# A change to a kernel

A Trainium2 kernel in raw Bass. Each change is traced through the code before it is run; then its result is given, and at the end why.

## The inputs

From the reference program:

~~~python
D_MODEL = 1024
BATCH = 1
SEQ = 256
DEPTH = 2
DEC_BATCH = 8
DEC_SEQ = 8
PAST_LEN = 2048
PAGE_SIZE = 128
A_HEADS = 8
A_HEAD_DIM = 64
A_WIDTH = A_HEADS * A_HEAD_DIM
DECAY_LORA = 64
AAA_LORA = 64
GATE_LORA = 128
A_PROJ = 3 * A_WIDTH + DECAY_LORA + AAA_LORA + GATE_LORA
B_BLOCKS = 8
B_WIDTH = 512
B_BLOCK = B_WIDTH // B_BLOCKS
CONV_W = 4
LRU_C = 8.0
C_HEADS = 4
C_KDIM = 128
C_VDIM = 128
C_KWIDTH = C_HEADS * C_KDIM
C_WIDTH = C_HEADS * C_VDIM
CHUNK = 64
N_IN = A_PROJ + 2 * B_WIDTH + 2 * C_KWIDTH + 2 * C_WIDTH + 3 * D_MODEL
D_FF = 2816
RMS_EPS = 1e-6
GN_EPS = 64e-5
kernel_name = 'hybrid_rwkv7_rglru_hgrn2_decode_step'
~~~

The reference program's inputs, by name, type and shape:

~~~text
x_prompt: float32 [1, 256, 1024]
x_sample: float32 [8, 8, 1024]
state_rwkv: float32 [2, 8, 8, 64, 64]
state_shift: float32 [2, 8, 1792]
state_lru: float32 [2, 8, 512]
state_conv: float32 [2, 8, 3, 512]
state_hgrn: float32 [2, 8, 4, 128, 128]
ffn1_pre_g: float32 [2, 1024]
ffn1_post_g: float32 [2, 1024]
ffn1_wg: float32 [2, 1024, 2816]
ffn1_wu: float32 [2, 1024, 2816]
ffn1_wd: float32 [2, 2816, 1024]
mix_pre_g: float32 [2, 1024]
mix_post_g: float32 [2, 1024]
w_in: float32 [2, 1024, 7936]
rwkv_mu: float32 [2, 1792]
rwkv_w0: float32 [2, 512]
rwkv_w2: float32 [2, 64, 512]
rwkv_a0: float32 [2, 512]
rwkv_a2: float32 [2, 64, 512]
rwkv_g2: float32 [2, 128, 512]
rwkv_k_k: float32 [2, 512]
rwkv_k_a: float32 [2, 512]
rwkv_r_k: float32 [2, 8, 64]
rwkv_ln_g: float32 [2, 512]
rwkv_ln_b: float32 [2, 512]
lru_conv_w: float32 [2, 4, 512]
lru_conv_b: float32 [2, 512]
lru_wa: float32 [2, 8, 64, 64]
lru_ba: float32 [2, 512]
lru_wx: float32 [2, 8, 64, 64]
lru_bx: float32 [2, 512]
lru_lam: float32 [2, 512]
hgrn_lb_logits: float32 [2, 512]
hgrn_norm_g: float32 [2, 512]
proj_a: float32 [2, 512, 1024]
proj_b: float32 [2, 512, 1024]
proj_c: float32 [2, 512, 1024]
w_out: float32 [2, 1024, 1024]
ffn2_pre_g: float32 [2, 1024]
ffn2_post_g: float32 [2, 1024]
ffn2_wg: float32 [2, 1024, 2816]
ffn2_wu: float32 [2, 1024, 2816]
ffn2_wd: float32 [2, 2816, 1024]
~~~

## The kernel

This version passes the check below. Parts that the changes do not touch are left out, as marked.

~~~python
from contextlib import ExitStack
import numpy as np
import concourse.bass as bass
from concourse import mybir
F32 = mybir.dt.float32
F32R = mybir.dt.float32r
U32 = mybir.dt.uint32
ALU = mybir.AluOpType
ACT = mybir.ActivationFunctionType
AX = mybir.AxisListType
P = 128
D = 1024
KD = D // P
L = 2
TP = 256
NB = 8
TS = 8
T = TP + NB * TS
DFF = 2816
KF = DFF // P
CH = 64
NCH = T // CH
HP = 4
BLK = 2048
EPS = 1e-6
GN_EPS = 64e-5
EM05 = float(np.exp(-0.5))
B_F1, B_A, B_B, B_C, B_G0, B_G1, B_PROJ, B_OUT, B_F2, NBLK = 0, 34, 42, 46, 54, 58, 66, 72, 76, 110
NFF = 2 * (B_A - B_F1)
Q_F1, Q_A, Q_B, Q_C, Q_G0, Q_G1, Q_PROJ, Q_OUT, Q_F2, NPAIR = 0, 26, 32, 36, 44, 48, 56, 68, 72, 98
A_ORDER = (0, 2, 4, 1, 3, 5)
def mixer_order():
    low_rank = [B_A + 6, B_A + 7]
    a = [B_A + i for i in A_ORDER]
    turns = [b for p in range(HP) for b in (B_C + 2 * p, B_C + 2 * p + 1, B_B + p)]
# ... lines 36 to 41 stand in the diff
        return B_A + h, 0
    h0, b = (H_A, B_A + 2) if h < H_PROJ else (H_PROJ, B_PROJ)
    return b + (h - h0) // 2, (h - h0) % 2
def last_half(j):
    if j < B_A + 2:
        return j - B_A
    return H_A + 2 * (j - B_A - 2) + 1 if j < B_B else H_PROJ + 2 * (j - B_PROJ) + 1
def half_homes():
    first = [("P0", "P3"), ("P1", "P4"), ("P2", "P5"), ("H0", "SS")]
    last = [("WB0", "LO"), ("WB1", "SS"), ("WA0", "U0"), ("WA1", "U1")]
# ... lines 52 to 66 left out
def constants():
# ... lines 68 to 71 left out
    parts = {
# ... lines 73 to 94 left out
def trunk(nc, xT, wstream, smallw, params, logits, consts, st_shift, st_rwkv, st_lru, st_conv, st_hgrn,
          yT, o_shift, o_rwkv, o_lru, o_conv, o_hgrn):
    ctx = ExitStack()
    with ctx:
        def sb(name, *shape):
            return ctx.enter_context(nc.sbuf_tensor(name, [P, *shape], F32))
        def shared(name, *shape, views=(), whole=()):
            with ExitStack() as before:
                split = [before.enter_context(nc.sbuf_tensor(n, [P, *s], F32R)) for n, s in views]
            for n, s in whole:
# ... lines 105 to 111 stand in the diff
        def const(name, *shape):
            a, w = CONST_AT[name]
            v = cst[:, a:a + w]
# ... lines 115 to 124 left out
        raw, parts = zip(*[shared(f"raw{i}", BLK, views=[(f"parts{i}", (BLK,))]) for i in range(2)])
# ... lines 126 to 131 left out
        lbc = sb("lbc", 2, 4)
        E = sb("E", 5, NCH, P)
        YE = sb("YE", NCH, P)
        epst = sb("epst", 3)
# ... lines 136 to 160 left out
        gate, pbc, oa, lo = ov[:, 0:24, :], ov[:, 24:48, :], ov[:, 48:52, :], ov[:, 52:64, :]
        ob, oc = pbc[:, 0:4, :], pbc[:, 8:12, :]
        pa = gate[:, 0:14, :]
        logd, cum, cumm, kk0, kp, bb, gam, igam, gamm = (gate[:, 14 + i, :] for i in range(9))
        gate_in = gate[:, 23, :]
        xs, dd = pair[:, 0:3, :], pair[:, 3:6, :]
        kksq, rkr, nrm = (dd[:, i, :] for i in range(3))
# ... lines 168 to 181 left out
        hq, hf, hk = xs[:, 0, :], xs[:, 1, :], xs[:, 2, :]
        pre, suf, gzs = dd[:, 0, :], dd[:, 1, :], dd[:, 2, :]
        qp, ks, att, sgq, sgf, sgz, osb, osq = (ho[:, i, :] for i in range(8))
        qps = qp, zs[:, :, :].rearrange("p c s -> p (c s)")[:, T:2 * T]
        kss = ks, ktok[:, :, :].rearrange("p c s -> p (c s)")[:, T:2 * T]
# ... lines 187 to 195 left out
        xc, lr, li, la = gate[:, 8:12, :], sq[:, 4:8, :], ho[:, 0:4, :], ho[:, 4:8, :]
# ... lines 197 to 219 left out
        dps = ctx.enter_context(nc.psum_tensor("dps", [P, 4, 512], F32))
# ... lines 221 to 236 left out
        S = {n: sem(n) for n in names}
        x_loaded = [sem(f"x_loaded{j}") for j in range(4)]
        w_loaded = [sem("w_loaded0"), sem("w_loaded1")]
        pre_loaded, pre_hi, pre_lo, pre_stored, turn_loaded, low_loaded = (
# ... lines 241 to 255 left out
        def tile_at(t, i):
            return t[:, i, :] if isinstance(i, int) else t[:, bass.ds(i, 1), :].rearrange("p a t -> p (a t)")
        def wait_block(eng, l, f, j):
            eng.wait_ge(S["block_done"], l * NFF + (j + (B_A * f + 3)))
        def wait_half(eng, l, h):
            eng.wait_ge(S["half_done"], l * NHALF + (h + 1))
        def wait_full(eng, l, j):
            eng.wait_ge(S["full_done"], l * (B_PROJ - B_G0) + (j - B_G0 + 1))
        def wait_turn(eng, l, g):
            eng.wait_ge(S["turn_done"], l * NTURN + (g + 1))
# ... lines 266 to 268 left out
        def product_at(li, c, n=1):
# ... lines 270 to 273 left out
        def _(sp):
            sp.dma_start(cst[:, 0:2 * P], consts[:, 0:2 * P]).then_inc(S["ones_loaded"], 16)
            for j in range(4):
                sp.dma_start(x[:, 2 * j:2 * j + 2, :], xT[:, 2 * j:2 * j + 2, :]).then_inc(x_loaded[j], 16)
# ... lines 278 to 280 left out
            def raw_free(l, j):
                if j < B_A + 2:
                    sp.wait_ge(S["lo_ready"], l * NFF + (j + 1))
                elif j < B_B + 2 or j >= B_PROJ + 2:
                    sp.wait_ge(S["half_lo"], l * NHALF + (last_half(j - 2) + 1))
                else:
                    wait_full(sp, l, j - 2)
            for l in range(L):
                if l == 0:
                    for s in range(2):
                        load(0, 0, 0, s)
                    sp.dma_start(cst[:, 2 * P:NCONST], consts[:, 2 * P:NCONST]).then_inc(S["const_loaded"], 16)
                with sp.Fori(1 - l, B_A // 2) as i:
                    for s in range(2):
                        sp.wait_ge(S["lo_ready"], l * NFF + i * 2 + (s + 1))
                        load(l, i, 0, s)
                order = mixer_order()
                for j in range(B_A, B_B):
                    s = j % 2
                    raw_free(l, j)
                    load(l, 0, order[j - B_A] - s, s)
# ... lines 302 to 321 stand in the diff
                    if j == B_G0 + 1:
                        sp.wait_ge(S["x_spilled"], l * 16 + 16)
                        sp.dma_start(x[:, :, :], yT).then_inc(S["x_back"], 16)
                with sp.Fori(0, B_A // 2 - 1) as i:
                    for s in range(2):
                        sp.wait_ge(S["lo_ready"], l * NFF + i * 2 + (B_A + 2 + s + 1))
                        load(l, i, B_F2 + 2, s)
            for j in range(4):
                sp.wait_ge(S["x_new"], 3 * L * 4 + j + 1)
                sp.dma_start(yT[:, 2 * j:2 * j + 2, :], x[:, 2 * j:2 * j + 2, :]).then_inc(S["y_stored"], 16)
            sp.wait_ge(S["y_stored"], 64)
        @block.gpsimd
# ... lines 334 to 339 stand in the diff
                pool.sem_inc(S[free], 1)
            def lay(t, l):
                return t[bass.ds(l, 1)]
            for l in range(L):
# ... lines 344 to 347 left out
                    .then_inc(S["shift_loaded"], 16)
                pool.dma_start(lru_in[:, :, :], lay(st_lru, l).rearrange("a p k n -> (a p) k n"))\
# ... lines 350 to 359 stand in the diff
                            pool.dma_start(pre_raw[h], wstream[l * NBLK + order[q], :, 1024 * h:1024 * h + 1024])\
                                .then_inc(pre_loaded[h], 16)
                        if q:
                            pool.dma_start(split_store[g, :, :], pre_high[h].bitcast(F32)).then_inc(pre_stored[h], 16)
                    for h in range(2):
                        if q:
                            pool.wait_ge(pre_stored[h], (l * len(order) + q) * 16)
                            pool.sem_inc(S["presplit"], 1)
# ... lines 368 to 395 left out
                for p in range(4):
                    n = l * 4 + p
                    pool.wait_ge(S["oc_ready"], n + 1)
# ... lines 399 to 407 left out
            pool.wait_ge(S["shift_stored"], 16 * L)
            pool.wait_ge(S["lru_stored"], 32 * L)
            pool.wait_ge(S["ss_stored"], 32 * HP * L)
            pool.wait_ge(S["hs_stored"], 32 * 4 * L)
        @block.tensor
        def _(pe):
            pe.sem_inc(S["block_done"], 2)
            pe.wait_ge(S["ones_loaded"], 16)
            def block_in(l, half, s):
                pe.wait_ge(w_loaded[s], landed(l, half))
            def pair_wait(l, qhalf, s):
                pe.wait_ge(pair_free[s], l * (NPAIR // 2) + qhalf + 1)
            def product(out, h, k, n0, src, first, last):
                wh, wl = split_half(h)
                hi, lo_ = src
# ... lines 423 to 442 left out
            def half_tiles(l, h):
                j, c = half_block(h)
                pe.wait_ge(S["half_lo"], l * NHALF + (h + 1))
                if c == 0:
                    pair_wait(l, (Q_A + j - B_A - 2) // 2, j % 2)
# ... lines 448 to 469 left out
            def turn_pieces(l, p):
                done = [0]
                def some(n):
                    for i in range(done[0], done[0] + n):
                        j, part, c, k = i // 16, i // 8 % 2, i // 4 % 2, i // 8 % 2 * 4 + i % 4
# ... lines 475 to 486 stand in the diff
                        if i % 8 == 7:
                            m.then_inc(S["turn_done"], 1)
# ... lines 489 to 493 left out
            def pre_sum(l, idx, j):
                pe.wait_ge(S["sq_ready"], l * 24 + (4 * idx + j + 1))
                for k in (2 * j, 2 * j + 1):
                    m = pe.matmul(mx[:, 3, 0:T], ones, u[:, k, :], start=k == 0, stop=k == KD - 1,
                                  skip_group_check=True)
# ... lines 499 to 516 left out
            def split_tiles(s, kt, hi, lo_, half, first=True, last=True, k0=0, norm=None, ends=None):
                wh, wl = (v[s][:, 0:kt * 256].rearrange("p (k n) -> p k n", k=kt) for v in (whi, wlo))
                order = [(c, k, 0) for c in range(2) for k in range(kt)]
                if norm:
                    order = [(c, k, 0) for k in range(2) for c in range(2)]
                    order += [(c, k, j) for j in range(1, 4) for c in range(2) for k in (2 * j, 2 * j + 1)]
                for c, k, j in order:
# ... lines 524 to 529 left out
                    for i, (w, v) in enumerate(((wh, hi), (wh, lo_), (wl, hi))):
                        m = pe.matmul(dps[:, 2 * half + c, 0:T], w[:, k, c * P:(c + 1) * P], v[:, k0 + k, :],
                                      start=first and k == 0 and i == 0, stop=last and k == kt - 1 and i == 2,
                                      skip_group_check=True)
# ... lines 534 to 539 left out
            def ffn(l, b, q, f):
                def split_in(i, j):
                    pe.wait_ge(S["lo_ready"], l * NFF + i * 2 + (B_A * f + j + 3))
# ... lines 543 to 551 left out
                for j in range(12):
                    half, part = j // 3, j % 3
                    pe.wait_ge(S["lo_ready"], l * NFF + (B_A * f + KF + j + 3))
                    if part == 0:
                        pair_wait(l, (q + KF + half) // 2, half % 2)
                    pe.wait_ge(S["h_ready"], l * 22 + (11 * f + 1 + (4, 8, 11)[part]))
# ... lines 558 to 560 left out
            def key_sums(l, p):
                n = l * HP + p
                pe.wait_ge(S["kksq_ready"], n + 1)
                pe.matmul(mx[:, 3, 0:T], blk, kksq, start=True, stop=True).then_inc(S["kn_done"], 1)
# ... lines 565 to 572 left out
            def attention(l, p, chunks_):
                n = l * HP + p
                for c in chunks_:
                    if c >= 2:
                        pe.wait_ge(S["abq_ready"], n * 5 + (c - 1))
                    pe.matmul(mx[:, c % 2, 0:256], E[:, 2, c, :], E[:, 0:2, c, :], start=True, stop=True,
                              skip_group_check=True)
                    pe.matmul(mx[:, c % 2, 256:512], E[:, 3, c, :], E[:, 0:2, c, :], start=False, stop=True,
                              skip_group_check=True).then_inc(S["abq_done"], 1)
            def rwkv_pair(l, p, more, gate_part=None):
                n = l * HP + p
                dense_part = turn_pieces(l, p)
# ... lines 585 to 597 left out
                m.then_inc(S["tok_done"], 1)
                pe.wait_ge(S["ao_ready"], n * 6 + 1)
                pe.wait_ge(S["tok_ready"], n * 3 + 2)
# ... lines 601 to 613 stand in the diff
                    pe.wait_ge(S["tinv_ready"], n * 5 + li)
                    if li == 2:
                        pe.wait_ge(S["tinvt_ready"], n * 5 + 1)
# ... lines 617 to 696 left out
                dense_part(3)
                if more:
                    attention(l, p + 1, (2, 3))
                dense_part(3)
                if more:
                    attention(l, p + 1, (4,))
            def hgrn_head(l, p):
# ... lines 704 to 710 stand in the diff
                m.then_inc(S["ht_done"], 1)
                dense_part(3)
                pe.wait_ge(S["hq_ready"], n + 1)
                for a, b in SPAN:
                    m = pe.matmul(mx[0:b - a, 0, a:b], hk[:, a:b], hq[:, a:b], start=True, stop=True)
                m.then_inc(S["att_done"], 1)
                for li in range(7):
                    dense_part(2 if li in (4, 5, 6) else 1)
                    pe.wait_ge(S["qk_ready"], n * 7 + (li + 1))
# ... lines 720 to 756 left out
            for l in range(L):
# ... lines 758 to 761 left out
                def low_rank(kind):
# ... lines 763 to 767 left out
                    a, b, which = ((0, CH, 0), (CH, P, 0), (0, P, 1))[kind]
# ... lines 769 to 805 left out
                for h in range(H_PROJ, H_OUT):
                    br, s, part = (h - H_PROJ) // 4, (h - H_PROJ) // 2 % 2, h % 2
# ... lines 808 to 810 left out
                    pair_wait(l, (Q_PROJ + 4 * br + 2 * s) // 2, part)
# ... lines 812 to 827 left out
                for h in range(H_OUT + 2, NHALF):
# ... lines 829 to 832 left out
                    for k in range(KD):
                        if h == NHALF - 1 and k == 0:
                            added_sum(l, 3)
                        elif h == NHALF - 1 and k == KD - 1:
                            next_sum(l, 3)
                        m = product(dps[:, 2 * (j % 2) + c, 0:T], h, k, 0, (merged_hi, merged_lo), k == 0, k == KD - 1)
                    m.then_inc(S["half_done"], 1)
                post_sum(l, 3)
                ffn(l, B_F2, Q_F2, 1)
        @block.scalar
# ... lines 843 to 849 stand in the diff
            def high_input(l, name, j, ready=None):
                m = fn(uh[:, 2 * j, :], x[:, 2 * j, :], ACT.Copy, scale=gain(l, name, 2 * j))
# ... lines 852 to 855 left out
                fn(uh[:, 2 * j + 1, :], x[:, 2 * j + 1, :], ACT.Copy, scale=gain(l, name, 2 * j + 1))\
# ... lines 857 to 867 left out
            def read_squared(l, s, k, name):
# ... lines 869 to 871 left out
                fn(ho[:, k + 1, :], src[:, 1, :], ACT.Copy, scale=gain(l, name, k + 1)).then_inc(pair_free[s], 1)
# ... lines 873 to 880 left out
            def split_hi(l, i, j, s, f):
                act.wait_ge(w_loaded[s], i * 16 + landed(l, ((B_F1, B_F2)[f] + j) // 2))
                wait_block(act, l, f, i * 2 + (j - 2))
                fn(whi[s][:, :], raw[s][:, :], ACT.Copy).then_inc(S["hi_ready"], 1)
            def read_pair(l, j, s, dst, f, n=2):
                if j < B_B:
                    wait_half(act, l, last_half(j))
                elif j < B_G0:
                    wait_turn(act, l, 2 * (j - B_B) + 1)
                else:
                    wait_full(act, l, j)
# ... lines 892 to 910 stand in the diff
                        wait_block(act, l, f, KF + j)
                        read_squared(l, j // 3 % 2, j // 3 * 2, post)
                    if j < 10:
                        split_hi(l, 0, KF + j + 2, j % 2, f)
                    if f == 0 and j == 1:
                        presplit_hi(l, KF // 2)
# ... lines 917 to 923 left out
                wait_block(act, l, f, KF + 11)
# ... lines 925 to 935 left out
            def high(l, h):
                j, c = half_block(h)
# ... lines 938 to 944 stand in the diff
                    wait_block(act, l, 0, B_A - 1)
                elif h == H_PROJ:
# ... lines 947 to 951 left out
                fn(split_half(h)[0], full_half(h), ACT.Copy).then_inc(S["half_hi"], 1)
            def key_square(n):
                act.wait_ge(S["kk0_ready"], n + 1)
                fn(kksq, kk0, ACT.Square).then_inc(S["kksq_ready"], 1)
# ... lines 956 to 958 left out
            def decays(n):
# ... lines 960 to 962 left out
                fn(gamm, cumm, ACT.Exp).then_inc(S["gam_ready"], 1)
                for h in range(2):
                    r = slice(CH * h, CH * h + CH)
                    m = fn(E[r, 4, :, r], chunks(xs[r, 2, :]), ACT.Copy)
                m.then_inc(S["ve_ready"], 1)
            def read_turn(l, p, i):
# ... lines 969 to 976 stand in the diff
                fn(btok[:, :, :], chunks(mx23[:, 0:640]), ACT.Copy).then_inc(S["tok_ready"], 1)
                act.wait_ge(S["tok_done"], n * 3 + 2)
                fn(ktok[:, :, :], chunks(mx01[:, 0:640]), ACT.Copy).then_inc(S["tok_ready"], 1)
                act.wait_ge(S["tok_done"], n * 3 + 3)
                fn(vtok[:, :, :], chunks(mx[:, 2, 0:T]), ACT.Copy).then_inc(S["tok_ready"], 1)
# ... lines 982 to 1003 left out
                fn(y_, mx[:, 3, 0:T], ACT.Copy).then_inc(S["yt_ready"], 1)
# ... lines 1005 to 1007 left out
                fn(sd, mx[:, 3, 0:T], ACT.Sqrt, scale=1.0 / CH, bias=epst[:, 1:2]).then_inc(S["sd_ready"], 1)
# ... lines 1009 to 1011 left out
            def head_functions(l, p):
                for dst, t in ((sgq, 8), (sgf, 12), (sgz, 20)):
                    fn(dst, tile_at(pbc, p + t), ACT.Sigmoid)
                fn(hv, tile_at(pbc, p + 16), ACT.Copy).then_inc(S["hsig_ready"], 1)
            def hgrn_head(l, p, more):
                n = l * 4 + p
                act.wait_ge(S["ht_done"], n * 2 + 1)
# ... lines 1019 to 1025 stand in the diff
                    fn(branch_hi[p], src[:, :, :], ACT.Copy).then_inc(S["branch_hi"], 1)
                act.wait_ge(S["ht_done"], n * 2 + 2)
                fn(kt3[:, 0:2, :], mx[:, 3, 0:2 * P].rearrange("p (c v) -> p c v", c=2), ACT.Copy)
                fn(kt3[0:CH, 2, :], mx[0:CH, 3, 2 * P:3 * P], ACT.Copy).then_inc(S["ht_ready"], 1)
                act.wait_ge(S["o_done"], n + 1)
                fn(osb, mx[:, 3, 0:T], ACT.Copy)
                fn(osq, mx[:, 3, 0:T], ACT.Square).then_inc(S["osq_ready"], 1)
                act.wait_ge(S["om_done"], n + 1)
                fn(hrt, mx[:, 2, 0:T], ACT.Sqrt, scale=1.0 / P, bias=epst[:, 0:1]).then_inc(S["osd_ready"], 1)
# ... lines 1035 to 1042 left out
            for l in range(L):
# ... lines 1044 to 1056 left out
                act.wait_ge(S["zero_ready"], 4)
# ... lines 1058 to 1081 left out
                def high_normed(i):
                    act.wait_ge((S["u_half"], S["u_full"])[i], l + 1)
                    act.wait_ge(S["x_spilled"], l * 16 + 16)
                    fn(nh[:, 4 * i:4 * i + 4, :], u[:, 4 * i:4 * i + 4, :], ACT.Copy).then_inc(S["nh_ready"], 1)
# ... lines 1086 to 1121 left out
                fn(lge, pbc[:, 4:8, :], ACT.Gelu_apprx_tanh).then_inc(S["gelu_ready"], 1)
# ... lines 1123 to 1129 left out
                for h in range(H_PROJ + 2, H_OUT + 4):
                    if h < H_OUT + 3:
                        high(l, h)
                    if h == H_PROJ + 5:
                        act.wait_ge(S["oc_ready"], l * 4 + 5)
                        fn(branch_hi[2], oc[:, :, :], ACT.Copy).then_inc(S["branch_hi"], 1)
                    if h >= H_OUT:
                        k = 2 * (h - H_OUT)
                        act.wait_ge(S["merged_ready"], l * 4 + (h - H_OUT + 1))
                        fn(merged_hi[:, k:k + 2, :], merged[:, k:k + 2, :], ACT.Copy).then_inc(S["merged_hi"], 1)
# ... lines 1140 to 1157 left out
        def _(dve):
            def tt(out, a, b, op):
                return nc.vector.tensor_tensor(out, a, b, op)
            def mul(out, a, b):
                return nc.vector.tensor_tensor(out, a, b, ALU.mult)
            def stt(out, in0, scalar, in1, op0, op1):
                return nc.vector.scalar_tensor_tensor(out=out, in0=in0, scalar=scalar, in1=in1, op0=op0, op1=op1)
            def ts(out, in0, s1, op0, s2=None, op1=None):
                if op1 is None:
                    return nc.vector.tensor_scalar(out, in0, s1, None, op0)
                return nc.vector.tensor_scalar(out, in0, s1, s2, op0, op1)
            fence = dve.drain
            dve.sem_inc(S["x_new"], 4)
            dve.sem_inc(S["lo_ready"], 2)
            dve.sem_inc(S["h_ready"], 1)
            dve.sem_inc(S["oa_ready"], 1)
# ... lines 1174 to 1181 stand in the diff
            fence()
            for i in range(L):
                m = tt(lgt[:, i, :], lg[:, i, :], lgt[:, 2, :], ALU.subtract)
            m.then_inc(S["lgexp_in"], 1)
            def lower_bounds():
                dve.wait_ge(S["lgexp_out"], 1)
                tt(lgt[:, 0, :], lgt[:, 2, :], lgt[:, 3, :], ALU.add)
# ... lines 1189 to 1196 left out
            def low_half(l, h):
                hi, lo_ = split_half(h)
# ... lines 1199 to 1205 left out
                tt(lo_, full_half(h), hi.bitcast(F32), ALU.subtract).then_inc(S["half_lo"], 1)
# ... lines 1207 to 1212 left out
            def low_input(l, n, name, j, rest=None):
                def low(k):
                    return stt(ul[:, k, :], x[:, k, :], gain(l, name, k), uh[:, k, :].bitcast(F32), ALU.mult, ALU.subtract)
                if j == 0:
                    dve.wait_ge(S["uh_first"], l * 3 + (n + 1))
                    low(0).then_inc(S["u_first"], 1)
# ... lines 1219 to 1224 left out
                low(2 * j + 1).then_inc(S["u_ready"], 1)
# ... lines 1226 to 1254 left out
                        renew(slice(2 * j + 2, 2 * j + 4)).then_inc(S["x_new"], 1)
            def split_lo(l, f, i, j, s):
                dve.wait_ge(S["hi_ready"], l * NFF + i * 2 + (B_A * f + j + 1))
# ... lines 1258 to 1274 stand in the diff
                    mul(h32, dps[:, 2:4, 0:T], gs[:, :, :]).then_inc(pair_free[1], 1)
                    fence()
                    times_scale(h32, h32)
                    fence()
                    nc.vector.tensor_copy(tiles_at(hfh, i * 2, 2), h32)
                    fence()
# ... lines 1281 to 1286 stand in the diff
                    split_lo(l, f, 0, KF + j, j % 2)
                    if f == 0 and j == 3:
                        presplit_lo(l, KF // 2)
# ... lines 1290 to 1322 left out
            def half(kind, h, a, b):
                r = slice(CH * h, CH * h + CH)
                return mul(E[r, kind, :, r], chunks(a[r, :]), chunks(b[r, :]))
            r_, k_, v_ = (xs[:, i, :] for i in range(3))
            def prepare(l, p, step):
# ... lines 1328 to 1331 left out
                elif step == 1:
                    token_shift(l, pa, 0, 3, p, parts=(1,))
                    fence()
                    mul(kk0, k_, pcol("rwkv_k_k", p).to_broadcast([P, T])).then_inc(S["kk0_ready"], 1)
# ... lines 1336 to 1342 left out
                elif step == 3:
                    tt(cumm, cum, logd, ALU.subtract).then_inc(S["cumm_ready"], 1)
                    stt(rkr, r_, pcol("rwkv_r_k", p), kp, ALU.mult, ALU.mult).then_inc(S["rkr_ready"], 1)
                elif step == 4:
                    dve.wait_ge(S["rk_done"], n + 1)
                    mul(tile_at(oa, p), mx[:, 3 if p else 1, 0:T], v_).then_inc(S["rkv_ready"], 1)
# ... lines 1349 to 1358 left out
            def masks(l, p, chunks_):
                n = l * HP + p
                for c in chunks_:
                    dve.wait_ge(S["abq_done"], n * 5 + (c + 1))
                    mask = mask_p if c < NCH - 1 else mask_s
                    mul(abq[:, c, :, :].rearrange("p (a k) s -> p a (k s)", a=2),
                        mx[:, c % 2, :].rearrange("p (a m) -> p a m", a=2),
                        mask.unsqueeze(1).to_broadcast([P, 2, 2 * P])).then_inc(S["abq_ready"], 1)
            def rwkv_pair(l, p, more):
# ... lines 1368 to 1417 left out
                for c in range(NCH - 1):
                    g = gchunk[:, c:c + 1]
                    dve.wait_ge(S["p_done"], n * 4 + (c + 1))
                    ts(pn[:, :], mx[:, 0, 0:CH], -1.0, ALU.mult).then_inc(S["pn_ready"], 1)
# ... lines 1422 to 1430 left out
                    else:
                        ts(st[:, 1, :], mx[:, 3, 0:CH], g, ALU.mult).then_inc(S["s_ready"], 1)
# ... lines 1433 to 1442 left out
                maskb = mask_b.unsqueeze(2).to_broadcast([P, NB, CH])
                def own_stream(src):
                    mul(tmpb, streams(src), maskb)
                    fence()
                    nc.vector.tensor_reduce(ps1[:, :], tmpb.rearrange("p b v -> p v b"), AX.X, ALU.add)
                    fence()
                dve.wait_ge(S["sp_done"], n + 1)
# ... lines 1450 to 1463 stand in the diff
                    r = slice(CH * h, CH * h + CH)
                    m = tt(YE[r, NCH - 1, r], mx[r, 3, 0:CH], ps1[r, :], ALU.add)
                m.then_inc(S["ye4_ready"], 1)
                dve.wait_ge(S["sst_done"], n + 1)
                tt(ssn[:, :, :], ss[:, :, :], streams(mx[:, 0, :]), ALU.add)
                fence()
                mul(ssn[:, :, :], ssn[:, :, :], gstream[:, :].unsqueeze(2).to_broadcast([P, NB, CH]))\
# ... lines 1471 to 1476 left out
                stt(dev, mx[:, 2, 0:T], -1.0 / CH, y_, ALU.mult, ALU.add).then_inc(S["dev_ready"], 1)
# ... lines 1478 to 1490 left out
                mul(tile_at(oa, p), dev, tile_at(lo, p + 8)).then_inc(S["oa_ready"], 1)
# ... lines 1492 to 1518 left out
            def rglru(l):
# ... lines 1520 to 1528 left out
                stt(lb_, lb_, 1.0, lth, ALU.add, ALU.mult).then_inc(S["b2_ready"], 1)
# ... lines 1530 to 1547 left out
                mul(ob, lr, lge).then_inc(S["ob_ready"], 1)
                nc.vector.tensor_copy(lbc[:, 1, :], tile_at(lbt, l))
                fence()
                ts(lbc[:, 0, :], lbc[:, 1, :], -1.0, ALU.mult, 1.0, ALU.add)
                fence()
            def low_branch(l, br):
# ... lines 1554 to 1570 stand in the diff
                                              mask.unsqueeze(1).to_broadcast([P, 2, P]),
# ... lines 1572 to 1597 stand in the diff
                        mul(qps[1], hq, pre)
                    dve.wait_ge(S["att_done"], n * 8 + (li + 2))
                    keep(level[:, li, :], (li + 1) % 2, li < 3)
# ... lines 1601 to 1603 left out
                mul(hvb[0:CH, :, :], vt3[0:CH, 2, :].unsqueeze(1).to_broadcast([CH, NB, P]),
                    mask_b[0:CH, :].unsqueeze(2).to_broadcast([CH, NB, P])).then_inc(S["hb_ready"], 1)
                glast = pre[:, TP:T].rearrange("p (b t) -> p b t", b=NB)[:, :, TS - 1:TS]
                dve.wait_ge(S["hs_loaded"], n * 16 + 16)
                mul(hsn[:, :, :], hs[:, :, :], glast.to_broadcast([P, NB, P]))
                dve.wait_ge(S["hst1_done"], n + 1)
                nc.vector.tensor_copy(hst[:, 0, :], mx[:, 2, 0:P])
                fence()
                stt(hst[:, 1, :], hst[:, 0, :], pre[:, TP - 1:TP], mx[:, 2, P:2 * P], ALU.mult, ALU.add)\
# ... lines 1613 to 1618 stand in the diff
                nc.vector.reciprocal(hrs, hrt)
                fence()
                mul(osb, osb, hrs)
                fence()
                stt(tile_at(oc, p), osb, pcol("hgrn_norm_g", p), gzs, ALU.mult, ALU.mult).then_inc(S["oc_ready"], 1)
                fence()
            for l in range(L):
                nc.vector.tensor_copy(prm[:, :], tile_at(prm_all, l)).then_inc(S["prm_ready"], 1)
# ... lines 1627 to 1631 left out
                if l == 0:
                    dve.wait_ge(S["const_loaded"], 16)
                    dve.wait_ge(S["zero_ready"], 4)
# ... lines 1635 to 1643 left out
                def read_a(i):
                    t, s = 2 * A_ORDER[i], i % 2
                    wait_half(dve, l, last_half(B_A + 2 + i))
                    return times_scale(pa[:, t:t + 2, :], dps[:, 2 * s:2 * s + 2, 0:T]).then_inc(pair_free[s], 1)
# ... lines 1648 to 1659 left out
                ts(spc[:, 5, :], spc[:, 3, :], 8.0, ALU.mult).then_inc(S["lam_ready"], 1)
# ... lines 1661 to 1712 left out
                for h in range(H_PROJ, H_OUT):
                    br, i, part = (h - H_PROJ) // 4, (h - H_PROJ) % 4, h % 2
# ... lines 1715 to 1754 left out
def weight_blocks(w, k_parts, width, l):
    w = w[l].reshape(w.shape[1] // P, P, w.shape[2])
    out = []
    for c in range(0, w.shape[2], width):
        k = 0
        for kt in k_parts:
            part = np.moveaxis(w[k:k + kt, :, c:c + width], 0, 1).reshape(P, -1)
# ... lines 1762 to 1769 left out
    I = {k: np.asarray(v) for k, v in inputs.items()}
# ... lines 1771 to 1826 left out
~~~

## The check

Each version is built for the chip and then run in the instruction-level simulator with its race detector on. The run must end, and the outputs must be finite and agree with the reference within bounds. A version can fail by a data race, a semaphore race, a deadlock, NaN or inf, wrong values, a read of memory that it has not written, or a refusal by the build. The simulator fills memory that was never written with NaN and refuses most reads of bytes that still belong to an earlier tile.

## Change 1, to the kernel above

~~~diff
--- before.py
+++ after.py
@@ -36,6 +36,7 @@
     return low_rank + a + turns
 H_A, H_PROJ, H_OUT, NHALF = 2, 14, 26, 34
 NTURN = 2 * (B_G0 - B_B)
+NSPLIT = NTURN - 2
 NLOAD = (NBLK - (B_G0 - B_B)) // 2
 def half_block(h):
     if h < H_A:
@@ -105,7 +106,7 @@
                 with ExitStack() as before:
                     split.append(before.enter_context(nc.sbuf_tensor(n, [P, *s], F32R)))
             return sb(name, *shape), *split
-        split_store = nc.dram_tensor("split_store", (L * NTURN, P, 1024), F32).ap()
+        split_store = nc.dram_tensor("split_store", (L * NSPLIT, P, 1024), F32).ap()
         def sem(name):
             return ctx.enter_context(nc.semaphore(name))
         cst = sb("cst", NCONST)
@@ -302,20 +303,23 @@
                     if j == B_A + 3:
                         sp.wait_ge(S["x_new"], l * 12 + 8)
                         sp.dma_start(yT, x[:, :, :]).then_inc(S["x_spilled"], 16)
-                for g in range(NTURN):
+                for g in range(NSPLIT):
+                    s = 1 - g % 2
                     if g < 2:
-                        raw_free(l, B_B + g)
+                        raw_free(l, B_B + s)
                     else:
                         wait_turn(sp, l, g - 2)
-                    sp.dma_start(raw[g % 2][:, 0:1024],
+                    sp.dma_start(raw[s][:, 0:1024],
                                  wstream[l * NBLK + order[B_B - B_A + g // 2], :, 1024 * (g % 2):1024 * (g % 2) + 1024])\
                         .then_inc(turn_loaded[g % 2], 16)
-                    sp.wait_ge(S["presplit"], l * NTURN + g + 2)
-                    sp.dma_start(parts[g % 2][:, 1024:2048].bitcast(F32), split_store[l * NTURN + g, :, :])\
+                    sp.wait_ge(S["presplit"], l * NSPLIT + g + 2)
+                    sp.dma_start(parts[s][:, 1024:2048].bitcast(F32), split_store[l * NSPLIT + g, :, :])\
                         .then_inc(low_loaded[g % 2], 16)
+                wait_turn(sp, l, NSPLIT - 2)
+                sp.dma_start(raw[1][:, :], wstream[l * NBLK + order[B_G0 - 1 - B_A], :, :]).then_inc(turn_loaded[0], 16)
                 for j in range(B_G0, B_F2 + 2):
                     if j < B_G0 + 2:
-                        wait_turn(sp, l, NTURN - 2 + j - B_G0)
+                        wait_turn(sp, l, NSPLIT - 1 + 2 * (j - B_G0))
                     else:
                         raw_free(l, j)
                     load(l, 0, j - j % 2, j % 2)
@@ -334,6 +338,8 @@
         def _(pool):
             pool.dma_start(prm_all[:, :, :], params.rearrange("l p n -> p l n")).then_inc(S["prm_loaded"], 16)
             pool.dma_start(lg[:, :, :], logits).then_inc(S["lg_loaded"], 16)
+            nc.gpsimd.memset(epst[:, 0:1], EPS).then_inc(S["zero_ready"], 1)
+            nc.gpsimd.memset(epst[:, 1:2], GN_EPS).then_inc(S["zero_ready"], 1)
             nc.gpsimd.memset(E[:, :, :, :], 0.0).then_inc(S["zero_ready"], 1)
             nc.gpsimd.memset(YE[:, :, :], 0.0).then_inc(S["zero_ready"], 1)
             for free in ("lru_free", "ss_free", "hs_free", "presplit"):
@@ -350,10 +356,10 @@
                     .then_inc(S["lru_loaded"], 16)
                 pool.dma_start(conv_in[:, :, :, :].rearrange("p k b n -> p k (b n)"),
                                lay(st_conv, l).rearrange("a p k n -> (a p) k n")).then_inc(S["lru_loaded"], 16)
-                order = mixer_order()[B_B - B_A:]
+                order = mixer_order()[B_B - B_A:][:NSPLIT // 2]
                 for q in range(len(order) + 1):
                     for h in range(2):
-                        g = l * NTURN + 2 * (q - 1) + h
+                        g = l * NSPLIT + 2 * (q - 1) + h
                         if q:
                             pool.wait_ge(pre_lo[h], l * len(order) + q)
                         if q < len(order):
@@ -475,12 +481,21 @@
                         b, g = B_B + 3 * p + j, 6 * p + i // 8
                         if i % 16 == 0:
                             pair_wait(l, (Q_B + 3 * p + j) // 2, b % 2)
+                        if g >= NSPLIT:
+                            if i % 16 == 0:
+                                pe.wait_ge(turn_loaded[0], (l * (NTURN // 2) + g // 2) * 16 + 16)
+                            w = raw[1][:, :].rearrange("p (k n) -> p k n", k=KD)
+                            m = pe.matmul(dps[:, 2 * (b % 2) + c, 0:T], w[:, k, c * P:(c + 1) * P], u[:, k, :],
+                                          start=k == 0, stop=k == KD - 1, skip_group_check=True)
+                            if i % 8 == 7:
+                                m.then_inc(S["turn_done"], 1)
+                            continue
                         if i % 8 == 0:
-                            pe.wait_ge(S["turn_hi"], l * NTURN + g + 1)
-                            pe.wait_ge(low_loaded[g % 2], (l * (NTURN // 2) + g // 2) * 16 + 16)
+                            pe.wait_ge(S["turn_hi"], l * NSPLIT + g + 1)
+                            pe.wait_ge(low_loaded[g % 2], (l * (NSPLIT // 2) + g // 2) * 16 + 16)
                             if g < 2:
                                 pe.wait_ge(S["nl_ready"], l * 3 + 2 * g + 1)
-                        hi, low = (parts[g % 2][:, a:a + 1024].rearrange("p (k n) -> p k n", k=4) for a in (0, 1024))
+                        hi, low = (parts[1 - g % 2][:, a:a + 1024].rearrange("p (k n) -> p k n", k=4) for a in (0, 1024))
                         for t, (w, v) in enumerate(((hi, nh[:, k, :]), (hi, nl[k]), (low, nh[:, k, :]))):
                             m = pe.matmul(dps[:, 2 * (b % 2) + c, 0:T], w[:, k % 4, c * P:(c + 1) * P], v,
                                           start=k == 0 and t == 0, stop=k == KD - 1 and t == 2, skip_group_check=True)
@@ -601,13 +616,13 @@
                 for c in range(NCH):
                     m = pe.transpose(mx01[:, c * P:(c + 1) * P], ao[0][:, c, :], ident)
                 m.then_inc(S["z_done"], 1)
-                dense_part(4)
+                dense_part(3)
                 pe.wait_ge(S["tok_ready"], n * 3 + 3)
                 for li in range(1, 6):
                     nch = NCH if li <= 2 else NCH - 1
                     nt = NCH if li < 2 else NCH - 1 if li < 5 else 0
                     if li > 1:
-                        dense_part(1)
+                        dense_part(2 if li == 2 else 1)
                     if li == 4 and more:
                         key_sums(l, p + 1)
                     pe.wait_ge(S["ao_ready"], n * 6 + (li + 1))
@@ -704,7 +719,10 @@
                 n = l * 4 + p
                 SPAN = [(0, P), (P, 2 * P), (2 * P, T)]
                 dense_part = pieces(l, B_G1 + 2 * p, Q_G1 + 2 * p)
-                pe.wait_ge(S["oc_ready"], n + 1)
+                if p:
+                    pe.wait_ge(S["osd_ready"], n)
+                else:
+                    pe.wait_ge(S["oc_ready"], n + 1)
                 pe.wait_ge(S["hsig_ready"], n + 1)
                 for c, (a, b) in enumerate(SPAN):
                     m = pe.transpose(mx[0:b - a, 2, c * P:(c + 1) * P], hv[:, a:b], ident)
@@ -843,7 +861,7 @@
         def _(act):
             def fn(out, in_, f, **kw):
                 return nc.scalar.activation(out, in_, f, **kw)
-            act.wait_ge(S["zero_ready"], 4)
+            act.wait_ge(S["zero_ready"], 2)
             def root(l, idx):
                 act.wait_ge(S["sum_done"], l * 6 + (idx + 1))
                 fn(rt[:, :], mx[:, 3, 0:T], ACT.Sqrt, scale=1.0 / D, bias=epst[:, 0:1]).then_inc(S["rt_ready"], 1)
@@ -892,19 +910,22 @@
                 return fn(dst, dps[:, 2 * s:2 * s + n, 0:T], f)
             def presplit_hi(l, i):
                 for h in range(2):
-                    act.wait_ge(pre_loaded[h], l * (NTURN * 8) + 16 + i * 16)
-                    act.wait_ge(S["presplit"], l * NTURN + 1 + i * 2)
+                    act.wait_ge(pre_loaded[h], l * (NSPLIT * 8) + i * 16)
+                    act.wait_ge(S["presplit"], l * NSPLIT + i * 2 - 1)
                     fn(pre_high[h], pre_raw[h], ACT.Copy).then_inc(pre_hi[h], 1)
             def ffn(l, b, f):
                 q = (Q_F1, Q_F2)[f]
                 post = ("ffn1_post_g", "ffn2_post_g")[f]
-                with act.Fori(0, KF // 2) as i:
+                def upper(i, ahead):
                     split_hi(l, i, 2, 0, f)
                     act.wait_ge(pair_free[0], l * (NPAIR // 2) + i + (q // 2 + 2))
                     fn(gs[:, :, :], gs[:, :, :], ACT.Silu).then_inc(S["silu_ready"], 1)
-                    if f == 0:
+                    if ahead:
                         presplit_hi(l, i)
                     split_hi(l, i, 3, 1, f)
+                upper(0, False)
+                with act.Fori(1, KF // 2) as i:
+                    upper(i, f == 0)
                 sqrt_table()
                 for j in range(11):
                     if j % 3 == 2:
@@ -938,7 +959,7 @@
                 if c == 0:
                     act.wait_ge(w_loaded[j % 2], landed(l, j // 2))
                 if h == 0:
-                    act.wait_ge(S["presplit"], l * NTURN + NTURN + 1)
+                    act.wait_ge(S["presplit"], l * NSPLIT + NSPLIT + 1)
                 elif h == 1:
                     wait_block(act, l, 0, B_A - 2)
                 elif h == 2:
@@ -969,8 +990,10 @@
                 j, t = B_B + 3 * p + i, 8 + 4 * p + 2 * i if i < 2 else 2 * p
                 read_pair(l, j, j % 2, pbc[:, t:t + 2, :], ACT.Copy).then_inc(pair_free[j % 2], 1)
             def turn_high(l, g):
-                act.wait_ge(turn_loaded[g % 2], (l * (NTURN // 2) + g // 2) * 16 + 16)
-                fn(parts[g % 2][:, 0:1024], raw[g % 2][:, 0:1024], ACT.Copy).then_inc(S["turn_hi"], 1)
+                if g >= NSPLIT:
+                    return
+                act.wait_ge(turn_loaded[g % 2], (l * (NTURN // 2 - g % 2) + g // 2) * 16 + 16)
+                fn(parts[1 - g % 2][:, 0:1024], raw[1 - g % 2][:, 0:1024], ACT.Copy).then_inc(S["turn_hi"], 1)
             def rwkv_pair(l, p, more):
                 n = l * HP + p
                 act.wait_ge(S["tok_done"], n * 3 + 1)
@@ -1019,7 +1042,7 @@
                 fn(vt3[:, 0:2, :], mx[:, 2, 0:2 * P].rearrange("p (c v) -> p c v", c=2), ACT.Copy)
                 fn(vt3[0:CH, 2, :], mx[0:CH, 2, 2 * P:3 * P], ACT.Copy).then_inc(S["ht_ready"], 1)
                 if more:
-                    act.wait_ge(S["hq_ready"], n + 1)
+                    act.wait_ge(S["qk_ready"], n * 7 + 2)
                     head_functions(l, p + 1)
                 if p < 2:
                     src = oa if p == 0 else ob
@@ -1174,8 +1197,6 @@
             dve.sem_inc(S["oc_ready"], 1)
             dve.sem_inc(pair_free[0], 1)
             dve.sem_inc(pair_free[1], 1)
-            nc.vector.memset(epst[:, 0:1], EPS).then_inc(S["zero_ready"], 1)
-            nc.vector.memset(epst[:, 1:2], GN_EPS).then_inc(S["zero_ready"], 1)
             dve.wait_ge(S["lg_loaded"], 16)
             dve.wait_ge(S["prm_loaded"], 16)
             tt(lgt[:, 2, :], lg[:, 0, :], lg[:, 1, :], ALU.max)
@@ -1258,17 +1279,17 @@
                 tt(wlo[s][:, :], raw[s][:, :], whi[s][:, :].bitcast(F32), ALU.subtract).then_inc(S["lo_ready"], 1)
             def presplit_lo(l, i):
                 for h in range(2):
-                    dve.wait_ge(pre_hi[h], l * (NTURN // 2) + 1 + i)
+                    dve.wait_ge(pre_hi[h], l * (NSPLIT // 2) + i)
                     tt(pre_high[h], pre_raw[h], pre_high[h].bitcast(F32), ALU.subtract).then_inc(pre_lo[h], 1)
             def ffn(l, b, f):
                 q = (Q_F1, Q_F2)[f]
                 split_lo(l, f, 0, 1, 1)
                 scale(l, 4 * f)
-                with dve.Fori(0, KF // 2) as i:
+                def upper(i, ahead):
                     wait_block(dve, l, f, i * 2)
                     times_scale(gs[:, :, :], dps[:, 0:2, 0:T]).then_inc(pair_free[0], 1)
                     split_lo(l, f, i, 2, 0)
-                    if f == 0:
+                    if ahead:
                         presplit_lo(l, i)
                     dve.wait_ge(S["silu_ready"], l * 22 + i + (11 * f + 1))
                     wait_block(dve, l, f, i * 2 + 1)
@@ -1281,6 +1302,9 @@
                     tt(tiles_at(hfl, i * 2, 2), h32, tiles_at(hfh, i * 2, 2).bitcast(F32), ALU.subtract)
                     dve.drain().then_inc(S["h_ready"], 1)
                     split_lo(l, f, i, 3, 1)
+                upper(0, False)
+                with dve.Fori(1, KF // 2) as i:
+                    upper(i, f == 0)
                 if l == f == 0:
                     lower_bounds()
                 for j in range(2, 12):
@@ -1450,14 +1474,15 @@
                 own_stream(mx[:, 0, :])
                 stt(pn[:, :], mx[:, 1, 0:CH], -1.0, ps1[:, :], ALU.mult, ALU.subtract).then_inc(S["spn_ready"], 1)
                 if more:
-                    for h in range(2):
-                        half(0, h, kksq, gamm)
+                    half(0, 0, kksq, gamm)
                 dve.wait_ge(S["su_done"], n + 1)
                 nc.vector.tensor_copy(uu[:, :], mx[:, 0, 0:CH])
                 fence()
                 mul(ub, uu[:, :].unsqueeze(1).to_broadcast([P, NB, CH]), maskb)
                 mul(vb, vtok[:, NCH - 1, :].unsqueeze(1).to_broadcast([P, NB, CH]), maskb)\
                     .then_inc(S["suc_ready"], 1)
+                if more:
+                    half(0, 1, kksq, gamm)
                 dve.wait_ge(S["sy_done"], n + 1)
                 own_stream(mx[:, 2, :])
                 for h in range(2):
@@ -1554,17 +1579,35 @@
                 src = (oa, ob, oc)[br]
                 dve.wait_ge(S["branch_hi"], l * 3 + (br + 1))
                 tt(branch_lo[br], src[:, :, :], branch_hi[br].bitcast(F32), ALU.subtract).then_inc(S["branch_lo"], 1)
+            def factors(l, p, li):
+                h = 1 << li
+                e = T if li < 3 else TP
+                def part(v, which):
+                    return v[:, 0:e].rearrange("p (n w) -> p n w", w=2 * h)[:, :, which * h:which * h + h]
+                def edge(v, which):
+                    last = v[:, 0:e].rearrange("p (n w) -> p n w", w=2 * h)[:, :, which * h + h - 1:which * h + h]
+                    return last.to_broadcast([P, e // (2 * h), h])
+                fence()
+                mul(part(qps[li % 2], 1), part(hq, 1), part(pre, 1))
+                mul(part(kss[li % 2], 0), part(hk, 0), part(suf, 0)).then_inc(S["qk_ready"], 1)
+                mul(part(suf, 0), part(suf, 0), edge(pre, 1))
+                fence()
+                mul(part(pre, 1), part(pre, 1), edge(pre, 0))
+            def head_operands(l, p):
+                dve.wait_ge(S["hsig_ready"], l * 4 + p + 1)
+                mul(hq, sgq, tile_at(pbc, p + 8))
+                ts(hf, sgf, lbc[:, 0, :][:, bass.ds(p, 1)], ALU.mult, lbc[:, 1, :][:, bass.ds(p, 1)], ALU.add)
+                nc.vector.memset(suf, 1.0)
+                fence()
+                nc.vector.tensor_copy(pre, hf)
+                ts(hk, hf, -1.0, ALU.mult, 1.0, ALU.add).then_inc(S["hq_ready"], 1)
+                factors(l, p, 0)
             def hgrn_head(l, p):
                 n = l * 4 + p
-                dve.wait_ge(S["hsig_ready"], n + 1)
-                mul(hq, sgq, tile_at(pbc, p + 8))
-                ts(hf, sgf, lbc[:, 0, :][:, bass.ds(p, 1)], ALU.mult, lbc[:, 1, :][:, bass.ds(p, 1)], ALU.add)
+                if p == 0:
+                    head_operands(l, 0)
                 mul(gzs, sgz, tile_at(pbc, p + 20))
-                nc.vector.memset(suf, 1.0)
                 nc.vector.memset(att, 0.0)
-                fence()
-                nc.vector.tensor_copy(pre, hf)
-                ts(hk, hf, -1.0, ALU.mult, 1.0, ALU.add).then_inc(S["hq_ready"], 1)
                 def keep(mask, bank, small=True):
                     mask = mask.bitcast(U32)
                     nc.vector.copy_predicated(att[:, 0:TP].rearrange("p (c t) -> p c t", c=2),
@@ -1572,26 +1615,12 @@
                                               mx[:, bank, 0:TP].rearrange("p (c t) -> p c t", c=2))
                     if small:
                         nc.vector.copy_predicated(att[0:CH, TP:T], mask[0:CH, 0:CH], mx[0:CH, bank, TP:T])
-                def factors(li):
-                    h = 1 << li
-                    e = T if li < 3 else TP
-                    def part(v, which):
-                        return v[:, 0:e].rearrange("p (n w) -> p n w", w=2 * h)[:, :, which * h:which * h + h]
-                    def edge(v, which):
-                        last = v[:, 0:e].rearrange("p (n w) -> p n w", w=2 * h)[:, :, which * h + h - 1:which * h + h]
-                        return last.to_broadcast([P, e // (2 * h), h])
-                    fence()
-                    mul(part(qps[li % 2], 1), part(hq, 1), part(pre, 1))
-                    mul(part(kss[li % 2], 0), part(hk, 0), part(suf, 0)).then_inc(S["qk_ready"], 1)
-                    mul(part(suf, 0), part(suf, 0), edge(pre, 1))
-                    fence()
-                    mul(part(pre, 1), part(pre, 1), edge(pre, 0))
-                factors(0)
+                fence()
                 dve.wait_ge(S["att_done"], n * 8 + 1)
                 keep(ident, 0)
                 for li in range(7):
                     if li < 6:
-                        factors(li + 1)
+                        factors(l, p, li + 1)
                     else:
                         fence()
                         mul(kss[1], hk, suf).then_inc(S["hkt_ready"], 1)
@@ -1613,6 +1642,8 @@
                     .then_inc(S["hst1_ready"], 1)
                 dve.wait_ge(S["hst_done"], n + 1)
                 tt(hsn[:, :, :], hsn[:, :, :], streams(mx01), ALU.add).then_inc(S["hsn_ready"], 1)
+                if p < 3:
+                    head_operands(l, p + 1)
                 if p in (1, 2):
                     low_branch(l, p - 1)
                 dve.wait_ge(S["osd_ready"], n + 1)
~~~

### Trace

1. Hunks in order.
- H1, H2: `NTURN` = 2·(54−42) = 24, `NSPLIT` = 22; `split_store` gets L·22 rows.
- H3 (SP): turn loads for g < 22 into slot `s = 1 - g % 2`; one whole block into `raw[1]` on `turn_loaded[0]`; new `wait_turn` indices.
- H4 (Pool): two `epst` memsets move ahead of `E`, `YE` on `zero_ready`.
- H5 (Pool): presplit over 11 blocks.
- H6 (PE): g ≥ 22 multiplies `raw[1]` by `u`; `turn_hi`, `low_loaded` counts; `parts[1 - g % 2]`.
- H7 (PE): `dense_part` 4→3, li = 2 1→2.
- H8 (PE): head p > 0 waits `osd_ready` instead of `oc_ready`; `mx` banks 2, 0.
- H9 (ACT): opening wait `zero_ready` 4→2.
- H10 (ACT): `presplit_hi` counts; FFN trip 0 peeled.
- H11, H12 (ACT): `presplit` count; `turn_high` skips g ≥ 22.
- H13 (ACT): `head_functions(p + 1)` waits `qk_ready`.
- H14 (DVE): `epst` memsets removed.
- H15, H16 (DVE): `presplit_lo` counts, peel.
- H17 (DVE): `half(0, 1, ...)` moves later; writes `E`.
- H18–H20 (DVE): `factors`, `head_operands` lifted out; `head_operands(p + 1)` after `hsn_ready`.

2. `zero_ready`. Before: DVE 2 increments, Pool 2, every printed wait at 4. After: Pool alone, in the order `epst` 0, `epst` 1, `E`, `YE`. Can value 2 be met by `E` or `YE`? The Trainium skill, "TensorE: Matmul & The Clock Gate", calls GPSIMD strict FIFO per Q7 core, so no core finishes the third memset before the second; value 2 means both `epst` columns. The waits at 4 on ACT and DVE still cover `E`, `YE`. The removed DVE memsets carried no waits. `epst` is SBUF, legal for Pool.

3. Presplit chain, 11 blocks per layer. `presplit` starts at 1 and gains 22 per layer. Presplit calls: i = 1..10 in the loop, plus `KF // 2` = 11: eleven.
- l=0, i=1: `pre_loaded` ≥ 16 (q=0); `presplit` ≥ 1; DVE `pre_hi` ≥ 1; Pool q=1 `pre_lo` ≥ 1, stores rows 0, 1, `presplit` → 3.
- i=2: `pre_loaded` ≥ 32, `presplit` ≥ 3: both `pre_high` stored before the overwrite.
- i=11: 176, 21, `pre_hi` ≥ 11. End value 23 = `l * NSPLIT + NSPLIT + 1`.
- l=1, i=1: `l * (NSPLIT * 8)` = 176, +16 = 192, the twelfth load; `presplit` ≥ 23; `pre_hi` ≥ 12.
SP's `l * NSPLIT + g + 2`: g=0 needs 2 (row 0), g=21 needs 23; l=1, g=21 needs 45 and reads row 43 of 44. The peeled trip keeps i=0 of the other waits. All counts agree.

4. Slots. `last_half(j - 2)`: j=42 gives 2+2·4+1 = 11 (block 40, slot 0), j=43 gives 13 (block 41, slot 1). g=0 has s=1 and `raw_free(l, 43)`; g=1 has s=0 and `raw_free(l, 42)`: each slot waits for its own block. For g ≥ 2, `wait_turn(g - 2)` has the same parity, and PE's turn g−2 followed `turn_hi`, so ACT's read of `raw[s]` and PE's read of `parts[s]` are done. ACT's write of `parts[1][:, 0:1024]` now comes at g=0; whether any halves live in `parts` is set in omitted lines, so it is not decided here.

5. Whole block. Slot 1 was last used by g=20; `wait_turn(sp, l, 20)` frees it. j=54 (slot 0) waits turn 21, the last user of slot 0; j=55 (slot 1) waits 21+2 = 23, the last reader of `raw[1]`. Per layer `turn_loaded[0]` gets 11+1 = 12 loads, `turn_loaded[1]` 11, `low_loaded` 11 each. ACT: `NTURN // 2 - g % 2` gives 12 and 11; l=1, g=1 waits 192. PE at p=3, i=32: g=22, waits (12l+11)·16+16 = 192 for l=0, the twelfth load. `low_loaded`: l=1, g=0 waits 192. `turn_hi` gains 22 per layer. One DMA is in flight per semaphore.

6. Direct matmul. i=32..39: c 0 then 1, k=0..3; i=40..47: k=4..7. b=53, banks `dps` 2, 3, one group per bank, `start` at k=0, `stop` at k=7; `turn_done` at i=39, 47 gives 23, 24, and `read_pair` waits turn 2·11+1 = 23. `raw[1]` is F32 [128, 8, 256]; `u` already feeds `pre_sum`'s matmul beside `ones`. Are `u`'s bytes the normed input? `high_normed` copies `u` to `nh`, `turn_hi` follows it on ACT, and PE waited `nl_ready`. Whether anything overwrites `u` before p=3 is in omitted lines; the gate blocks loaded whole into `raw` follow directly. The split blocks take k<4 from columns 0:1024, matching `(k n)`.

7. H7: 4+1·4 = 8 before, 3+2+1·3 = 8 after. Total and piece order are unchanged.

8. H8. Transposes of head p write `mx` bank 2. Last printed reader in head p−1: ACT `fn(hrt, mx[:, 2, 0:T], ...)`, which raises `osd_ready` to n. DVE's reads of bank 2 precede `hst1_ready`, which comes before `head_operands` in DVE order and before PE's later wait on `hq_ready`; PE's waits within head p−1 are omitted. Bank 0: `tt(hsn, hsn, streams(mx01))` precedes `head_operands(p + 1)` on DVE's in-order queue, and the bank-0 matmul waits `hq_ready` ≥ n+1. That closes bank 0.

9. H13. ACT overwrites `sgq`, `sgf`, `sgz`, `hv`. DVE reads `sgz` in `mul(gzs, sgz, ...)`, now after `factors(0)`, so `hq_ready` would be too early. `qk_ready` ≥ 7n+2 comes from `factors(1)`, after `gzs` and a `fence()`. `hv` was read by the transposes behind `ht_done`. Cycle? `factors(1)` needs `att_done` ≥ 8n+1, which needs `osd_ready` (for p = 0 `oc_ready`), `hq_ready`, `hsig_ready` and `dense_part`; no later ACT step is visible in that chain.

10. `head_operands(p + 1)` early. It writes `hq`, `hf`, `hk`, `pre`, `suf`, `qps[0]` = `qp`, `kss[0]` = `ks`. The remainder of head p on DVE uses `hrt`, `osb`, `gzs`, `oc`: none is overwritten, since `gzs` and `memset(att)` stay behind. Could PE still read `qp` for the output of head p? The last step writes `qps[1]`, `kss[1]`; li=6 operands in slot 0 are released by `att_done` ≥ 8n+8, which DVE waited for. `pre` readers (`glast`, the `stt`) are earlier DVE instructions and a `fence()` precedes `tensor_copy(pre, hf)`. It reads `pbc` tile p+9; `oc` tile p is `pbc` 8+p, written later, distinct. `hsig_ready` ≥ n+2 follows ACT's waits on `ht_done` ≥ 2n+1 and `qk_ready` ≥ 7n+2. The new `fence()` orders `memset(att)` before `keep`; `factors(1)` fences first. `qk_ready` stays 7 per head. PE's bank-0 write for p+1 also needs `osd_ready`.

11. H17. `half(0, 1)` writes `E[64:128, 0]` later on DVE, after `suc_ready`, before the `sy_done` wait. PE's `attention` reads `E[:, 0:2]`; the increment that releases it is in omitted lines. The nearest printed one after the old position with both halves behind it is now `ye4_ready`; `suc_ready` precedes the moved write. This is not decided by printed lines. Inputs start in the same quadrant.

12. Weighing. Every recounted semaphore meets its producer for l=0 and l=1, slots match their frees, and no printed line gives a race, cycle or illegal operand. Open points lie in omitted lines: steps 4, 6, 8, 11. The riskiest new access is ACT's overwrite of `sgz` against the delayed `gzs` read, closed by `act.wait_ge(S["qk_ready"], n * 7 + 2)`; next is the bank-2 transpose, closed by `pe.wait_ge(S["osd_ready"], n)`. The version should pass.

Verdict before the run: it passes the check (chance of passing: 71 in 100).

### Result

The version passed the check. It also gave the right result on a Trainium2 chip.

## Why change 1 passed

A near version failed with a semaphore race:

~~~text
SemaphoreRace: SP (I-193) increments semaphore 251:turn_loaded1 from 176 to 192 and is not ordered after Activation (I-10054)'s wait for it >= 176, which can be met by SP (I-188) (incremented it to 176) and also by this update: on hardware the wait may pass after either.
~~~

From that version to this one:

~~~diff
--- before.py
+++ after.py
@@ -317,8 +317,5 @@
                         .then_inc(low_loaded[g % 2], 16)
                 wait_turn(sp, l, NSPLIT - 2)
-                for h in range(2):
-                    sp.dma_start(raw[1][:, 1024 * h:1024 * h + 1024],
-                                 wstream[l * NBLK + order[B_G0 - 1 - B_A], :, 1024 * h:1024 * h + 1024])\
-                        .then_inc(turn_loaded[h], 16)
+                sp.dma_start(raw[1][:, :], wstream[l * NBLK + order[B_G0 - 1 - B_A], :, :]).then_inc(turn_loaded[0], 16)
                 for j in range(B_G0, B_F2 + 2):
                     if j < B_G0 + 2:
@@ -486,6 +483,6 @@
                             pair_wait(l, (Q_B + 3 * p + j) // 2, b % 2)
                         if g >= NSPLIT:
-                            if i % 8 == 0:
-                                pe.wait_ge(turn_loaded[part], (l * (NTURN // 2) + g // 2) * 16 + 16)
+                            if i % 16 == 0:
+                                pe.wait_ge(turn_loaded[0], (l * (NTURN // 2) + g // 2) * 16 + 16)
                             w = raw[1][:, :].rearrange("p (k n) -> p k n", k=KD)
                             m = pe.matmul(dps[:, 2 * (b % 2) + c, 0:T], w[:, k, c * P:(c + 1) * P], u[:, k, :],
@@ -996,5 +993,5 @@
                 if g >= NSPLIT:
                     return
-                act.wait_ge(turn_loaded[g % 2], (l * (NTURN // 2) + g // 2) * 16 + 16)
+                act.wait_ge(turn_loaded[g % 2], (l * (NTURN // 2 - g % 2) + g // 2) * 16 + 16)
                 fn(parts[1 - g % 2][:, 0:1024], raw[1 - g % 2][:, 0:1024], ACT.Copy).then_inc(S["turn_hi"], 1)
             def rwkv_pair(l, p, more):
~~~

The weakest place is the extra load of the last turn block into `raw[1]`, the one turn load that falls outside the `for g in range(NSPLIT)` pattern. Its only guard is `wait_turn(sp, l, NSPLIT - 2)`, turn 20. That frees the bytes of slot 1. It also orders SP after ACT's wait for g = 20, `turn_loaded[0]` ≥ 176, because PE's turn 20 follows `turn_hi`. It says nothing of g = 21.

This version sends the block as one DMA with `.then_inc(turn_loaded[0], 16)`, so only the guarded semaphore moves, from 176 to 192.

The near version split the load and incremented `turn_loaded[h]`. For h = 1 that raised `turn_loaded1` from 176 to 192, while ACT's wait in `turn_high` for g = 21, (0·12 + 10)·16 + 16 = 176, lay outside the guard. I-188 is likely the g = 21 load and I-193 the second half.

The rule comes from the message: an increment must be ordered after every wait that it could also meet, or after the increments that such a wait counted. The Trainium skill, "DMA: Bandwidth & Descriptors", gives the hazard: with two DMAs in flight on one semaphore, the later one's engines can fill the count before the earlier data has landed. ACT could then copy a stale `raw[0]` (not run).

With 12 and 11 loads per layer, ACT's count becomes `NTURN // 2 - g % 2`.

The trace in hindsight. Step 5 decided it: turn 20 guards the whole load, the loads count 12 and 11, and one DMA is in flight per semaphore. It asserted that last point without tracing the chain through `turn_hi`.

Step 2 cites "TensorE: Matmul & The Clock Gate" for per-core FIFO order, which the page states.

Steps 4, 6, 8 and 11 rested on left-out lines: the homes of the halves, the survival of `u`, PE's waits inside a head, and the release of `attention` after `half(0, 1, ...)` moved. The race detector reported none of them. The chip run gave the right result, which supports `u` being intact.

To carry over. When an extra DMA is added on a semaphore that already counts loads, check that the wait before its issue comes after the last consumer wait on that same semaphore, or after the increments which that wait counts, and not only after the last reader of the destination buffer. Then recount the per-layer totals for each semaphore separately.
